# A change to a kernel

A Trainium2 kernel in raw Bass. Each change is traced through the code before it is run; then its result is given, and at the end why.

## The inputs

From the reference program:

~~~python
D_MODEL = 1024
BATCH = 1
SEQ = 1024
DEPTH = 2
DEC_BATCH = 8
DEC_SEQ = 8
PAST_LEN = 2048
PAGE_SIZE = 128
N_EVEN = (DEPTH + 1) // 2
N_ODD = DEPTH // 2
HEAD_DIM = 64
NSA_HEADS = 8
NSA_KV_HEADS = 2
NSA_GROUP = NSA_HEADS // NSA_KV_HEADS
CMP_BLOCK = 64
SEL_BLOCK = CMP_BLOCK
CMP_HIDDEN = 64
SEL_TOPK = 16
NSA_WINDOW = 512
SEL_FORCE = 1.0e4
SSM_HEADS = 8
SSM_HEAD_DIM = 64
SSM_D_INNER = SSM_HEADS * SSM_HEAD_DIM
SSM_GROUPS = 2
SSM_STATE = 128
SSM_CONV = 4
SSM_CHUNK = 128
SSM_CONV_DIM = SSM_D_INNER + 2 * SSM_GROUPS * SSM_STATE
SWA_HEADS = 16
SWA_KV_HEADS = 2
SWA_GROUP = SWA_HEADS // SWA_KV_HEADS
SWA_WINDOW = 128
FFN_HIDDEN = -(-8 * D_MODEL // (3 * 256)) * 256
Q_BLK = 128
RMS_EPS = 1e-6
NSA_WIDTH = NSA_HEADS * HEAD_DIM
NSA_KV_WIDTH = 2 * NSA_KV_HEADS * HEAD_DIM
EVEN_SPLITS = (NSA_WIDTH, NSA_KV_WIDTH, NSA_KV_WIDTH, NSA_KV_WIDTH, 3 * NSA_HEADS, SSM_D_INNER, SSM_CONV_DIM, SSM_HEADS)
EVEN_PROJ = sum(EVEN_SPLITS)
F32 = jnp.float32
~~~

The reference program's inputs, by name, type and shape:

~~~text
x_prompt: float32 [1, 1024, 1024]
x_sample: float32 [8, 8, 1024]
cache_nsa_cmp_kv: float32 [1, 160, 128, 2, 2, 64]
cache_nsa_slc_kv: float32 [1, 160, 128, 2, 2, 64]
state_nsa_win_kv: float32 [1, 8, 512, 2, 2, 64]
state_ssm: float32 [1, 8, 8, 64, 128]
state_ssm_conv: float32 [1, 8, 3, 1024]
state_swa_kv: float32 [1, 8, 128, 2, 2, 64]
page_table: int32 [8, 16]
norm_mix: float32 [2, 1024]
norm_ffn: float32 [2, 1024]
norm_final: float32 [1024]
w_in_even: float32 [1, 1024, 2848]
w_out_even: float32 [1, 1024, 1024]
cmp_pe_k: float32 [1, 64, 64]
cmp_w1_k: float32 [1, 64, 64, 64]
cmp_w2_k: float32 [1, 64, 64]
cmp_pe_v: float32 [1, 64, 64]
cmp_w1_v: float32 [1, 64, 64, 64]
cmp_w2_v: float32 [1, 64, 64]
ssm_conv_w: float32 [1, 4, 1024]
ssm_conv_b: float32 [1, 1024]
ssm_dt_bias: float32 [1, 8]
ssm_a_log: float32 [1, 8]
ssm_d: float32 [1, 8]
ssm_norm: float32 [1, 512]
w_in_odd: float32 [1, 1024, 1280]
w_out_odd: float32 [1, 1024, 1024]
swa_sinks: float32 [1, 16]
w_gate_up: float32 [2, 1024, 5632]
w_down: float32 [2, 2816, 1024]
~~~

## The kernel

This version passes the check below. Parts that the changes do not touch are left out, as marked.

~~~python
from contextlib import ExitStack
import numpy as np
import concourse.bass as bass
from concourse import mybir
F32 = mybir.dt.float32
F32R = mybir.dt.float32r
I32 = mybir.dt.int32
ALU = mybir.AluOpType
ACT = mybir.ActivationFunctionType
AX_X = mybir.AxisListType.X
P = 128
HALF = 64
D_MODEL = 1024
KC = D_MODEL // P
SEQ = 1024
NB = 8
DL = 8
TS = NB * DL
T = SEQ + TS
# ... lines 20 to 25 left out
HD = 64
G = 2
# ... lines 28 to 66 left out
def constants():
# ... lines 68 to 71 left out
    s0, s1 = slopes(G * R0), slopes(G * R1)
# ... lines 73 to 95 left out
    dn = t[:, None, None] - (j % DL)[None, None]
# ... lines 97 to 107 left out
    dn = t[:, None, None] - (j % DL)[None, None]
# ... lines 109 to 135 left out
        self.engine, self.sem, self.n = engine, sem, 0
# ... lines 137 to 140 left out
def build(nc, d, const):
    ctx = ExitStack()
    with ctx:
# ... lines 144 to 146 left out
        def sem(name):
            if name not in sems:
                sems[name] = ctx.enter_context(nc.semaphore(name))
            return sems[name]
        x0, h0, kv0, q0, z0, b0, w0 = 0, 8704, 17408, 24536, 28888, 33240, 42160
# ... lines 152 to 165 left out
        def at(start, *shape, parts=P):
            size = int(np.prod(shape))
            v = arena[0:parts, start:start + size]
            if len(shape) == 2:
                v = v.rearrange("p (a b) -> p a b", a=shape[0])
            if len(shape) == 3:
                v = v.rearrange("p (a b c) -> p a b c", a=shape[0], b=shape[1])
            if len(shape) == 4:
                v = v.rearrange("p (a b c e) -> p a b c e", a=shape[0], b=shape[1], c=shape[2])
            return v
# ... lines 176 to 189 left out
        ident = sb("ident", [P, P])
# ... lines 191 to 208 left out
        small = sb("small", [P, 64])
        ps = ctx.enter_context(nc.psum_tensor("ps", [P, 8, 512], F32))
# ... lines 211 to 318 left out
        CONV_W, CONV_B = 44, 76
# ... lines 320 to 333 left out
        cst = sqr[:].rearrange("p a b -> p (a b)")
# ... lines 335 to 364 left out
        def load(e, name, after=None):
# ... lines 366 to 380 left out
        def setup_dve(dve, E):
# ... lines 382 to 384 left out
            nc.vector.tensor_copy(sinkx.rearrange("p (h t) -> p h t", t=DL),
                                  row24[0:1, 0:16].unsqueeze(2).to_broadcast([1, 16, DL])).then_inc(sem("sinkx_set"), 1)
# ... lines 387 to 507 left out
        def norm_act(act, E, N):
# ... lines 509 to 514 left out
            nc.scalar.activation(rs_flat, rs_flat, ACT.Exp, scale=-0.5).then_inc(sem("norm_rstd"), 1)
            if N["split"]:
                for c in range(N["n"]):
                    act.wait_ge(sem("norm_raw"), E.after("norm_raw") + 1)
                    nc.scalar.copy(h_hi[c][:], h_raw[:, c]).then_inc(sem("norm_hi"), 1)
        def norm_dve(dve, E, N):
            v = nc.vector
            for c in range(1, N["n"], 2):
                dve.wait_ge(sem("norm_sq"), E.after("norm_sq", 2) + 2)
                v.tensor_tensor(N["sq"](c), N["sq"](c), N["sq"](c - 1), ALU.add).then_inc(sem("norm_pair"), 1)
# ... lines 525 to 628 left out
        def prep_act(act, E):
# ... lines 630 to 634 left out
            nc.scalar.activation(hv[1], hv[1], ACT.Exp, scale=-1.0).then_inc(sem("exp_dt"), 1)
        def prep_dve(dve, E):
# ... lines 637 to 660 left out
            v.tensor_tensor_scan(acum, hv[5], hv[0], 0.0, ALU.mult, ALU.add).then_inc(sem("dt_done"), 1)
# ... lines 662 to 696 left out
        def conv_act(act, E):
            act.wait_ge(sem("conv_stored"), 32)
            for c in range(XC):
                for out, taps in conv_taps(c):
                    i = nc.scalar.activation(out, taps[0], ACT.Identity, scale=cols[:, CONV_W + c:CONV_W + c + 1],
                                             bias=cols[:, CONV_B + c:CONV_B + c + 1])
# ... lines 703 to 723 left out
        def ssm_pe(pe, E):
            loaded(pe, "ssm_in")
            for c in range(NT):
# ... lines 727 to 730 left out
                for j in range(4):
                    nc.tensor.transpose(ps[0:n, 0, j * P:(j + 1) * P], xc[:, j, t], ident[:])
                for g in range(G):
                    nc.tensor.transpose(ps[0:n, 1, g * P:(g + 1) * P], xc[:, 4 + g, t], ident[:])
                    nc.tensor.matmul(ps[0:n, 2, g * P:g * P + n], xc[:, 4 + g, t], xc[:, 6 + g, t], start=True, stop=True)
                if c == PT:
                    nc.tensor.matmul(ps[0:TS, 1, 256:264], last_tok, dtok[0:TS, PT, 8:16], start=True, stop=True)
                    for h in range(SH):
                        j = h // 2
                        nc.tensor.matmul(ps[h % 2 * HD:(h % 2 + 1) * HD, 1, 272 + 8 * j:280 + 8 * j],
                                         ident[0:SH, h:h + 1].to_broadcast([SH, HD]),
                                         acum[:, SEQ + DL - 1:T:DL], start=True, stop=True)
                for h in range(SH):
                    mm = nc.tensor.matmul(ps[:, 3 + h // 4, (h % 4) * n:(h % 4 + 1) * n],
                                          ident[0:SH, h:h + 1].to_broadcast([SH, P]), acum[:, t], start=True, stop=True)
# ... lines 746 to 759 left out
                if c == PT - 1:
                    pe.wait_ge(sem("ssm_post_out"), PT)
                    for j in range(4):
                        mm = nc.tensor.transpose(ps[:, 5, j * P:(j + 1) * P], m_st[:, 2 * j:2 * j + 2], ident[:])
# ... lines 764 to 769 left out
            for b in range(NB + 1):
                if b < NB:
                    for j in range(4):
                        mm = nc.tensor.transpose(ps[:, 5 + 2 * (b % 2), j * P:(j + 1) * P], s0_in[:, b, j], ident[:])
# ... lines 774 to 790 left out
        def ssm_dve(dve, E):
            v, ch = nc.vector, E.chain
            loaded(dve, "ssm_in")
            for c in range(NT):
# ... lines 795 to 798 left out
                v.tensor_tensor(m_xdt[0:n], ps[0:n, 0].rearrange("p (h e) -> p h e", h=SH),
                                dtok[0:n, c, 0:8].unsqueeze(2).to_broadcast([n, SH, HD]), ALU.mult)
                if c == PT:
                    v.tensor_tensor(small[0:n, 0:8], ps[0:n, 1, 256:264], dtok[0:n, c, 8:16], ALU.subtract)
                v.tensor_tensor(m_cb[0:n, :, 0:n], ps[0:n, 2, 0:256].rearrange("p (g t) -> p g t", g=G)[:, :, 0:n],
                                (causal if c < PT else causal8).unsqueeze(1).to_broadcast([n, G, n]), ALU.mult)
                for g in range(G):
                    ac = ps[0:n, 3 + g, 0:4 * n].rearrange("p (h t) -> p h t", h=4)
                    dt = dtok[0:n, c, 8 + 4 * g:12 + 4 * g]
                    if c < PT:
                        v.tensor_tensor(small[0:n, 4 * g:4 * g + 4], ac[:, :, n - 1], dt, ALU.subtract)
                    i = v.tensor_tensor(m_seg[0:n, 4 * g:4 * g + 4, 0:n], ac, dt.unsqueeze(2).to_broadcast([n, 4, n]),
# ... lines 811 to 815 left out
                v.tensor_tensor(m_xw[0:n], m_xdt[0:n], small[0:n, 0:8].unsqueeze(2).to_broadcast([n, SH, HD]), ALU.mult)
                if c < PT:
                    ch(v.tensor_copy(small[:, 16:24], m_eac[:, :, n - 1]))
                for g in range(G):
                    e = m_eac[:, 4 * g:4 * g + 4, 0:n]
                    v.tensor_tensor(e, e, xc[:, 6 + g, t].unsqueeze(1).to_broadcast([P, 4, n]), ALU.mult)
                dve.wait_ge(sem("ssm_l"), c + 1)
                for g in range(G):
                    e = m_seg[0:n, 4 * g:4 * g + 4, 0:n]
                    i = v.tensor_tensor(e, e, m_cb[0:n, g, 0:n].unsqueeze(1).to_broadcast([n, 4, n]), ALU.mult)
# ... lines 826 to 831 left out
                else:
                    ch(v.tensor_tensor(m_st[:], m_st[:], small[:, 16:24].unsqueeze(2).to_broadcast([P, SH, HD]), ALU.mult))
                    v.tensor_tensor(m_st[:], m_st[:], ps[:, 5].rearrange("p (h e) -> p h e", h=SH), ALU.add)
                y = m_xdt[:].rearrange("p h e -> p (h e)").rearrange("p (j t) -> p j t", j=4)
                for j in range(4):
                    i = v.scalar_tensor_tensor(out=y[:, j], in0=xc[:, j, t], scalar=d_col[:, j:j + 1],
                                               in1=ps[:, 6, j * P:(j + 1) * P], op0=ALU.mult, op1=ALU.add)
# ... lines 839 to 843 left out
            t = slice(SEQ, T)
            dve.wait_ge(sem("s0t_used"), NB)
            y = m_cb[:].rearrange("p g t -> p (g t)").rearrange("p (j t) -> p j t", j=4)
            for j in range(4):
                i = v.scalar_tensor_tensor(out=y[:, j], in0=xc[:, j, t], scalar=d_col[:, j:j + 1],
                                           in1=ps[:, 6, j * TS:(j + 1) * TS], op0=ALU.mult, op1=ALU.add)
            ch(i)
            v.tensor_tensor(zT[:, :, t], zT[:, :, t], y, ALU.mult)
            for g in range(G):
                i = v.tensor_tensor(m_bd[g], m_bt[0:TS, g].unsqueeze(1).to_broadcast([TS, NB, SN]),
                                    own_seq.unsqueeze(2).to_broadcast([TS, NB, SN]), ALU.mult)
            i.then_inc(sem("bd_ready"), 1)
            for j in range(4):
                dve.wait_ge(sem("s_new_mm"), j + 1)
                for b in range(NB):
                    i = v.scalar_tensor_tensor(out=s0_in[:, b, j], in0=s0_in[:, b, j],
                                               scalar=small[:, 32 + 8 * j + b:33 + 8 * j + b],
                                               in1=ps[:, 2 * (j % 2) + b // 4, (b % 4) * SN:(b % 4 + 1) * SN],
                                               op0=ALU.mult, op1=ALU.add)
                i.then_inc(sem("s_new"), 1)
        def ssm_act(act, E):
            for c in range(NT):
                n = tile_n(c)
                act.wait_ge(sem("ssm_seg"), c + 1)
                if c == PT:
                    nc.scalar.activation(small[:, 32:64], ps[:, 1, 272:304], ACT.Exp)
                nc.scalar.copy(m_bt[0:n], ps[0:n, 1, 0:256].rearrange("p (g e) -> p g e", g=G))
                for g in range(G):
                    i = nc.scalar.activation(m_eac[:, 4 * g:4 * g + 4, 0:n],
                                             ps[:, 3 + g, 0:4 * n].rearrange("p (h t) -> p h t", h=4), ACT.Exp)
                i.then_inc(sem("ssm_act"), 1)
                nc.scalar.activation(small[0:n, 0:8], small[0:n, 0:8], ACT.Exp).then_inc(sem("ssm_de"), 1)
                act.wait_ge(sem("ssm_min"), c + 1)
                nc.scalar.activation(m_seg[0:n, :, 0:n], m_seg[0:n, :, 0:n], ACT.Exp).then_inc(sem("ssm_l"), 1)
            act.wait_ge(sem("ssm_fin_stored"), 16)
            for b in range(NB):
# ... lines 880 to 882 left out
                nc.scalar.copy(s0t, ps[:, 5 + 2 * (b % 2)]).then_inc(sem("s0t_ready"), 1)
# ... lines 884 to 900 left out
        hid_p = small[:, 0:32].rearrange("p (k n) -> p k n", k=2)
        kcp, vcp = cst[:, 0:PCB], cst[:, 128:256]
        cm, cden = cst[:, 256:320], cst[:, 320:384]
# ... lines 904 to 913 left out
        def cmp_pe(pe, E):
# ... lines 915 to 931 left out
            nc.tensor.transpose(ps[:, 3, 0:P], vcp, ident[:]).then_inc(sem("cmp_mm"), 1)
# ... lines 933 to 941 left out
            for i in range(PT):
                mm = nc.tensor.transpose(ps[:, 6 + i // 4, (i % 4) * P:(i % 4 + 1) * P], sc[:, i], ident[:])
            mm.then_inc(sem("cmp_mm"), 1)
        def cmp_act(act, E):
            for kv in range(2):
                act.wait_ge(sem("w1c_used"), kv + 1)
                nc.scalar.activation(hid_p[:, kv], ps[:, kv, 0:PT * G], ACT.Gelu_apprx_tanh, bias=peb[:, kv:kv + 1])\
                    .then_inc(sem("hid_p"), 1)
            act.wait_ge(sem("cmp_s"), 1)
            nc.scalar.activation(sc, sc, ACT.Exp).then_inc(sem("cmp_e"), 1)
        def cmp_dve(dve, E):
# ... lines 953 to 961 left out
            v.tensor_tensor(vbd, ps[:, 3, 0:P].unsqueeze(1).to_broadcast([P, R0, P]), cmp_diag, ALU.mult)
            dve.wait_ge(sem("cmp_mm"), 3)
            for g in range(G):
                s5, b5 = (x.rearrange("p i (r g n) -> p i r g n", r=R0, g=G)[:, :, :, g] for x in (sc, bias_cmp))
                i = v.tensor_tensor(s5, ps[:, 4 + g].rearrange("p (i r n) -> p i r n", i=PT, r=R0), b5, ALU.add)
# ... lines 967 to 970 left out
            v.tensor_tensor(s3, s3, cm.unsqueeze(2).to_broadcast([P, 64, PCB]), ALU.subtract).then_inc(sem("cmp_s"), 1)
            dve.wait_ge(sem("cmp_e"), 1)
            ch(v.tensor_reduce(cden, s3, AX_X, ALU.add))
            ch(v.tensor_scalar(cden, cden, 1e-30, None, ALU.max))
            ch(v.reciprocal(cden, cden))
# ... lines 976 to 979 left out
            v.tensor_tensor(s3, s3, cden.unsqueeze(2).to_broadcast([P, 64, PCB]), ALU.mult).then_inc(sem("cmp_p"), 1)
# ... lines 981 to 983 left out
        kS, kW = at(h0, 1, T)[:, 0], at(h0 + T, 1, T)[:, 0]
        bias_s = at(h0 + 2 * T, G, SEQ)
        bias_w = at(h0 + 2 * T + 2048, G, WIN0 + P)
        sp3 = [at(h0 + 2 * T + 3328 + k * 1024, 1, 1024)[:, 0] for k in range(3)]
# ... lines 988 to 991 left out
        negm, den8, scal = small[:, 0:4], small[:, 8:16], small[:, 16:24]
        loads["bias_in"] = [(bias_s, const["bias_slc"]), (bias_w, const["bias_win"])]
        UNITS = [(r, i, g, br) for r in range(R0) for i in range(PT) for g in range(G) for br in range(2)]
# ... lines 995 to 1004 left out
        def attn_pe(pe, E):
            for k, (dst0, col) in enumerate(((0, 256), (3, 512))):
                for i in range(NT):
                    n = tile_n(i)
                    mm = nc.tensor.transpose(ps[:, dst0 + i // 4, (i % 4) * P:(i % 4) * P + n],
                                             kvt[0:n, i, col:col + P], ident[0:n, 0:n])
# ... lines 1011 to 1013 left out
            n_units = len(UNITS)
            for step in range(n_units + 5):
                if step < n_units:
# ... lines 1017 to 1028 left out
                if 2 <= step < n_units + 2:
                    u = step - 2
                    pe.wait_ge(sem("at_exp"), u + 1)
                    for k in range(first_group[u], first_group[u + 1]):
# ... lines 1033 to 1035 left out
                        for b in range(n):
                            mm = nc.tensor.transpose(ps[:, 4 + k % 2, b * P:(b + 1) * P],
                                                     sp3[u % 3][:, (j + b) * P:(j + b + 1) * P], ident[:])
                        mm.then_inc(sem("at_tr"), 1)
                if 3 <= step < n_units + 3:
# ... lines 1041 to 1056 left out
                if step >= 8 and step % 4 == 0:
                    ri = step // 4 - 2
                    pe.wait_ge(sem("at_o"), ri + 1)
                    nc.tensor.transpose(ps[:, 6 + ri % 2, 384:512], ob[ri % 2].rearrange("p g e -> p (g e)"), ident[:])\
                        .then_inc(sem("at_ot"), 1)
        def copy_groups(e, copy, u, which):
            for k in range(first_group[u], first_group[u + 1]):
                _, j, n = groups[k]
                if k % 2 == which:
# ... lines 1066 to 1068 left out
                    copy(pt2[u % 2][:, j:j + n], ps[:, 4 + k % 2, 0:n * P].rearrange("p (j t) -> p j t", j=n))\
                        .then_inc(sem(f"at_copied{which}"), 1)
        def attn_dve(dve, E):
            v, ch = nc.vector, E.chain
            dve.wait_ge(sem("kt_tr"), 1)
            v.tensor_copy(kS[:], ps[:, 0:3].rearrange("p b c -> p (b c)")[:, 0:T]).then_inc(sem("kt_s"), 1)
            loaded(dve, "bias_in")
            n_units = len(UNITS)
            def finish(ri):
# ... lines 1078 to 1080 left out
                ch(v.reciprocal(scal[:, s:s + 4], den8[:, s:s + 4]))
# ... lines 1082 to 1088 left out
                for br in range(2):
                    for g in range(G):
                        k = g * 2 + br
                        ins = v.scalar_tensor_tensor(out=o[:, g], in0=bank[:, k * HD:(k + 1) * HD],
                                                     scalar=scal[:, s + k:s + k + 1], in1=o[:, g],
                                                     op0=ALU.mult, op1=ALU.add)
# ... lines 1095 to 1097 left out
            for step in range(n_units + 5):
                if step < n_units:
# ... lines 1100 to 1105 left out
                    bias = (bias_s, bias_w)[br]
# ... lines 1107 to 1111 left out
                    v.tensor_tensor_reduce(sp3[u % 3][:, 0:n],
                                           ps[:, 2 * (u % 2):2 * (u % 2) + 2].rearrange("p b c -> p (b c)")[:, 0:n],
                                           bias[:, g, bias.shape[2] - n:], -1.0, -NEG, ALU.add, ALU.min,
                                           negm[:, u % 4:u % 4 + 1]).then_inc(sem("at_scored"), 1)
                if 2 <= step < n_units + 2:
                    copy_groups(dve, v.tensor_copy, step - 2, 0)
                if step >= 7 and step % 4 == 3 and step // 4 - 1 < n_units // 4:
# ... lines 1119 to 1126 left out
        def attn_act(act, E):
            act.wait_ge(sem("kt_tr"), 2)
            nc.scalar.copy(kW, ps[:, 3:6].rearrange("p b c -> p (b c)")[:, 0:T]).then_inc(sem("kt_w"), 1)
            n_units = len(UNITS)
            def out(ri):
                r, i = UNITS[4 * ri][:2]
                act.wait_ge(sem("at_ot"), ri + 1)
                nc.scalar.copy(oN[:, r, toks(i)], ps[:, 6 + ri % 2, 384:512]).then_inc(sem("at_oT"), 1)
            for step in range(n_units + 5):
                if step < n_units:
# ... lines 1137 to 1142 left out
                    nc.scalar.activation(sp3[u % 3][:, 0:n], sp3[u % 3][:, 0:n], ACT.Exp, scale=-1.0,
                                         bias=negm[:, u % 4:u % 4 + 1], accum_out=den8[:, s:s + 1])\
                        .then_inc(sem("at_exp"), 1)
                if 2 <= step < n_units + 2:
                    copy_groups(act, nc.scalar.copy, step - 2, 1)
                if step >= 9 and step % 4 == 1:
                    out(step // 4 - 2)
            out(n_units // 4 - 1)
# ... lines 1151 to 1153 left out
        kts, ktw = at(kv0, NPAGE, P), at(kv0 + 2048, 4, P)
        rw = [at(kv0 + 2560 + s * 1024, 4, 256) for s in range(2)]
        dec_cmp, dec_blk = at(kv0 + 4608, 1, NCB)[:, 0], at(kv0 + 4640, 1, NCB)[:, 0]
        dec_off, dec_new = at(kv0 + 4672, 1, BLK)[:, 0], at(kv0 + 4736, NB // 2, TS)
        over, tok_rows = at(kv0 + 4992, 1, P)[:, 0], at(kv0 + 5120, NB // 2, P, parts=TS)
        pick, dec_win = at(kv0 + 5632, 1, 24)[:, 0], at(kv0 + 5656, 1, WIN0)[:, 0]
        pts, ptw = at(q0, NPAGE, P), at(q0 + 2048, 4, P)
        dw = at(q0 + 2560, 1, WIN0 + TS)[:, 0]
        earlier = at(q0 + 3136, 1, NCB * NCB)[:, 0]
        imp, selb = at(q0 + 4160, NB // 2, NCB), at(after_s, NB // 2, NCB + 1)
# ... lines 1164 to 1193 left out
        def dec_pe(pe, E):
# ... lines 1195 to 1214 left out
            for bp in range(NB // 2):
                for b2 in range(2):
# ... lines 1217 to 1219 left out
                    for j in range(5):
                        bank = group(k)
                        k += 1
                        for i in range(4):
                            src = rs[b][:, 4 * j + i, 0:P] if j < 4 else rw[b2][:, i, 0:P]
                            mm = nc.tensor.transpose(bank[:, i * P:(i + 1) * P], src, ident[:])
# ... lines 1226 to 1240 left out
                for j in range(6):
                    bank = group(k)
                    k += 1
                    if j < 5:
                        for i in range(4):
                            src = ds[:, 8 * j + 2 * i:8 * j + 2 * i + 2].rearrange("p a b -> p (a b)") if j < 4 \
                                else dw[:, i * P:(i + 1) * P]
                            mm = nc.tensor.transpose(bank[:, i * P:(i + 1) * P], src, ident[:])
                    else:
                        nc.tensor.transpose(bank[0:TS, 0:P], ds[:, NCB], ident[:])
                        nc.tensor.transpose(bank[0:TS, P:2 * P], dw[:, WIN0:], ident[:])
                        mm = nc.tensor.transpose(bank[0:NCB, 2 * P:3 * P], pc[:, bp], ident[:])
# ... lines 1253 to 1266 left out
        def dec_copies(e, copy, which, kinds, bp, b=None):
            for k, (kind, gp, gb, j) in enumerate(dgroups):
# ... lines 1269 to 1277 left out
                if kind == "k":
                    i = copy(kts[:, 4 * j:4 * j + 4], b4)
                elif kind == "kw":
                    i = copy(ktw, b4)
                elif kind == "p":
                    i = copy(pts[:, 4 * j:4 * j + 4], b4)
                elif kind == "pw":
                    i = copy(ptw, b4)
                else:
                    copy(ptx[:, 0:2], b4[0:TS, 0:2])
                    i = copy(ptx[0:NCB, 2], bank[0:NCB, 2 * P:3 * P])
                i.then_inc(sem(f"dt_cp{which}"), 1)
        def dec_act(act, E):
            act.wait_ge(sem("dt_cs"), 1)
            nc.scalar.activation(pc, pc, ACT.Exp).then_inc(sem("dt_ce"), 1)
            for bp in range(NB // 2):
                dec_copies(act, nc.scalar.copy, 1, ("k", "kw"), bp)
                act.wait_ge(sem("dt_ms"), bp + 1)
                nc.scalar.activation(ds, ds, ACT.Exp, scale=-1.0, bias=small[:, 0:1], accum_out=small[:, 2:3])
                act.wait_ge(sem("dt_mw"), bp + 1)
                nc.scalar.activation(dw, dw, ACT.Exp, bias=small[:, 1:2], accum_out=small[:, 3:4])\
                    .then_inc(sem("dt_e"), 1)
                dec_copies(act, nc.scalar.copy, 1, ("p", "pw", "px"), bp)
        def dec_dve(dve, E):
# ... lines 1302 to 1304 left out
            m4, d4 = small[:, 8:12], small[:, 12:16]
            gp = ra.rearrange("p a b -> p (a b)")[:, 0:96].rearrange("p (b n) -> p b n", b=4)
            ch(v.tensor_tensor(gp, ps[:, 1, 0:96].rearrange("p (b n) -> p b n", b=4),
                               pick.unsqueeze(1).to_broadcast([P, 4, 24]), ALU.mult))
            ch(v.tensor_reduce(grow, gp.rearrange("p b (h k) -> p b k h", k=3), AX_X, ALU.add))
            ch(v.tensor_tensor(pc, ps[:, 0, 0:P].rearrange("p (b n) -> p b n", b=4),
                               dec_cmp.unsqueeze(1).to_broadcast([P, 4, NCB]), ALU.add))
            ch(v.tensor_reduce(m4, pc, AX_X, ALU.max))
            v.tensor_tensor(pc, pc, m4.unsqueeze(2).to_broadcast([P, 4, NCB]), ALU.subtract).then_inc(sem("dt_cs"), 1)
            dve.wait_ge(sem("dt_ce"), 1)
            ch(v.tensor_reduce(d4, pc, AX_X, ALU.add))
            ch(v.reciprocal(d4, d4))
            v.tensor_tensor(pc, pc, d4.unsqueeze(2).to_broadcast([P, 4, NCB]), ALU.mult).then_inc(sem("dt_pc"), 1)
            dve.wait_ge(sem("dt_c"), 2)
            ch(v.tensor_copy(imp, ps[:, 2, 0:P].rearrange("p (b n) -> p b n", b=4)))
            for bp in range(NB // 2):
                other = imp[:, bp].unsqueeze(1).to_broadcast([P, NCB, NCB])
                this = imp[:, bp].unsqueeze(2).to_broadcast([P, NCB, NCB])
# ... lines 1323 to 1325 left out
                ch(v.tensor_tensor(ra, ra, rb, ALU.add))
                ch(v.tensor_reduce(selb[:, bp, 0:NCB], ra, AX_X, ALU.add))
            s = selb[:, :, 0:NCB]
            ch(v.tensor_scalar(s, s, TOPK - 1.5, -NEG, ALU.is_lt, ALU.mult))
            ch(v.tensor_scalar(s, s, NEG, None, ALU.add))
            v.tensor_tensor(s, s, dec_blk.unsqueeze(1).to_broadcast([P, 4, NCB]), ALU.add)
            v.memset(selb[:, :, NCB:], 0.0)
            ch(v.tensor_tensor(pc, pc, grow[:, :, 0:1].to_broadcast([P, 4, NCB]), ALU.mult))
            v.tensor_copy(small[:, 16:17], small[:, 8:9]).then_inc(sem("dt_sel"), 1)
            for bp in range(NB // 2):
                dec_copies(dve, v.tensor_copy, 0, ("k", "kw"), bp)
                dve.wait_ge(sem("dt_qk"), 2 * bp + 2)
                v.tensor_tensor(ds[:, 0:NCB], ps[:, 0:4].rearrange("p a (b c) -> p (a b) c", c=BLK),
                                dec_off.unsqueeze(1).to_broadcast([P, NCB, BLK]), ALU.add)
                v.tensor_tensor(ds[:, NCB], ps[:, 5, 0:TS], dec_new[:, bp], ALU.add)
                v.tensor_tensor(dw[:, 0:WIN0], ps[:, 4], dec_win, ALU.add)
                ch(v.tensor_tensor(dw[:, WIN0:], ps[:, 5, TS:2 * TS], dec_new[:, bp], ALU.add))
                v.tensor_tensor_reduce(ds, ds, selb[:, bp].unsqueeze(2).to_broadcast([P, NCB + 1, BLK]), -1.0, -NEG,
                                       ALU.add, ALU.min, small[:, 0:1]).then_inc(sem("dt_ms"), 1)
                ch(v.tensor_reduce(small[:, 1:2], dw, AX_X, ALU.max))
                v.tensor_scalar(small[:, 1:2], small[:, 1:2], -1.0, None, ALU.mult).then_inc(sem("dt_mw"), 1)
                dve.wait_ge(sem("dt_e"), bp + 1)
                ch(v.reciprocal(small[:, 4:6], small[:, 2:4]))
                ch(v.tensor_tensor(small[:, 4:6], small[:, 4:6], grow[:, bp, 1:3], ALU.mult))
                v.tensor_scalar(ds, ds, small[:, 4:5], None, ALU.mult)
                v.tensor_scalar(dw, dw, small[:, 5:6], None, ALU.mult).then_inc(sem("dt_p"), 1)
# ... lines 1352 to 1368 left out
        def residual_dve(dve, E):
            for u in range(KC):
                E.unit_wait(u % 2)
                for j, (a, b) in enumerate(SPLIT):
                    i = nc.vector.tensor_tensor(xT[:, u, a:b], xT[:, u, a:b], ps[:, 3 * (u % 2) + j, 0:b - a], ALU.add)
# ... lines 1374 to 1421 left out
        def ffn_act(act, E):
            for f, e in FGROUPS:
                for k in range(f, e):
# ... lines 1425 to 1430 left out
                    nc.scalar.copy(a_hi[k - f][:], a_raw[:, k - f]).then_inc(sem("hidden_hi"), 1)
# ... lines 1432 to 1438 left out
                    dve.wait_ge(unit_free[0], E.seen[0])
                    h = a_raw[:, k - f]
                    for j, (a, b) in enumerate(SPLIT):
                        i = v.tensor_tensor(h[:, a:b], h[:, a:b], ps[:, 3 + j, 0:b - a], ALU.mult)
                    i.then_inc(unit_free[1], 1)
                    dve.wait_ge(sem("hidden_hi"), E.after("hidden") + 1)
                    v.tensor_tensor(a_lo[k - f][:], h, f32(a_hi[k - f][:]), ALU.subtract).then_inc(sem("hidden_split"), 1)
                residual_dve(dve, E)
        oT1 = xc
        def proj1_pe(pe, E):
            token_major_pe(pe, E, [256])
            for rp in range(4):
                w = E.next_panel()
                for s in range(2):
                    mm = dense_unit(pe, E, s, range(KC), lambda n: w[:, n, s * P:(s + 1) * P], lambda k: hT[:, k])
                    mm.then_inc(unit_ready[s], 1)
                E.free_panel(unit_ready[1], E.seen[1])
        def proj1_out(E, ns, which, scaled, copy):
            token_major_out(E, ns, copy, which, [256], kvt1)
            for r in range(R1):
                if r % 2 != which:
                    E.pass_unit(r % 2)
                    continue
                E.unit_wait(which)
                for j, (a, b) in enumerate(SPLIT):
# ... lines 1464 to 1477 stand in the diff
                mm = nc.tensor.transpose(ps[:, i // 4, (i % 4) * P:(i % 4) * P + n], kvt1[0:n, i, 0:P], ident[0:n, 0:n])
            mm.then_inc(sem("kt1_tr"), 1)
            pe.wait_ge(sem("kt1"), 1)
            n_units = len(U1)
            for step in range(n_units + 4):
                if step < n_units:
                    r, i2 = U1[step]
                    if step >= 2:
                        pe.wait_ge(sem("sw_scored"), step - 1)
                    for k in range(4):
                        i, g = 2 * i2 + k // 2, k % 2
                        half = slice(g * HD, (g + 1) * HD)
                        o = P if i == 0 else 0
                        c = (k // 2) * 2 * P
                        mm = nc.tensor.matmul(ps[:, 2 * (step % 2) + g, c + o:c + 2 * P],
# ... lines 1493 to 1500 stand in the diff
                        if u:
                            pe.wait_ge(sem(f"sw_copied{ii}"), u)
                        for k in range(4):
                            g, j = k // 2, k % 2
# ... lines 1505 to 1514 stand in the diff
                    if u >= 2:
                        pe.wait_ge(sem("sw_oT"), u - 1)
                    for k in range(4):
                        i, g = 2 * i2 + k // 2, k % 2
                        js = (1,) if i == 0 else (0, 1)
                        for j in js:
                            mm = nc.tensor.matmul(ps[:, 6 + u % 2, k * HD:(k + 1) * HD], pt1[u % 2][:, (k // 2) * 4 + g * 2 + j],
# ... lines 1522 to 1529 stand in the diff
                                                 o1[u % 2][:, 2 * ii:2 * ii + 2].rearrange("p g e -> p (g e)"), ident[:])
                    mm.then_inc(sem("sw_ot"), 1)
        def swa_copy(e, copy, u, ii):
            e.wait_ge(sem("sw_tr"), 2 * u + ii + 1)
            if u >= 2:
                e.wait_ge(sem("sw_pv"), u - 1)
            src = ps[:, 4 + ii].rearrange("p (k t) -> p k t", k=4)
            dst = pt1[u % 2][:, 4 * ii:4 * ii + 4]
            if U1[u][1] == 0 and ii == 0:
                src, dst = src[:, 1::2], dst[:, 1::2]
            copy(dst, src).then_inc(sem(f"sw_copied{ii}"), 1)
        def swa_dve(dve, E):
            v, ch = nc.vector, E.chain
            dve.wait_ge(sem("kt1_tr"), 1)
# ... lines 1544 to 1557 stand in the diff
                    if i2:
                        i = v.tensor_tensor(s4, b4, bias.unsqueeze(2).to_broadcast([P, 2, 2, 2 * P]), ALU.add)
                    else:
                        v.memset(s4[:, :, 0, 0:P], NEG)
                        v.tensor_tensor(s4[:, :, 1], b4[:, :, 1], bias, ALU.add)
# ... lines 1563 to 1613 stand in the diff
        sd1 = at(kv0 + 4352, NB, WIN1 + TS)
        pd1, pn1 = at(z0, NB, P), at(z0 + 1024, NB, P, parts=TS)
        new1 = at(z0 + 2048, NB, TS)
        loads["dec1_in"] = [(raw1, d["state_swa_kv"][0].rearrange("b p a g e -> p b (a g e)")), (buf1, const["swa_buf"])]
        loads["new1_in"] = [(new1, const["swa_new"])]
        def swa_dec_pe(pe, E):
            loaded(pe, "dec1_in")
            for b in range(NB):
                mm = nc.tensor.transpose(ps[:, b // 4, (b % 4) * P:(b % 4 + 1) * P], raw1[:, b, 0:P], ident[:])
            mm.then_inc(sem("sd_mm"), 1)
            pe.wait_ge(sem("sd_k"), 1)
            for b in range(NB):
                nc.tensor.matmul(ps[:, 2 + b // 4, (b % 4) * P:(b % 4 + 1) * P], qbd1[:, b], kb1[:, b], start=True, stop=True)
                mm = nc.tensor.matmul(ps[:, 4, b * TS:(b + 1) * TS], qbd1[:, b], kT1[:, SEQ:], start=True, stop=True)
            mm.then_inc(sem("sd_mm"), 1)
            pe.wait_ge(sem("sd_p"), 1)
            for b in range(NB):
                nc.tensor.transpose(ps[:, 5 + b // 4, (b % 4) * P:(b % 4 + 1) * P], sd1[:, b, 0:P], ident[:])
                mm = nc.tensor.transpose(ps[0:TS, 7 * (1 - b // 4), (b % 4) * P:(b % 4 + 1) * P], sd1[:, b, P:], ident[:])
            mm.then_inc(sem("sd_mm"), 1)
            pe.wait_ge(sem("sd_pt"), 1)
            pe.wait_ge(sem("sd_pn"), 1)
            for b in range(NB):
                out = ps[:, 2 + b // 4, (b % 4) * P:(b % 4 + 1) * P]
                nc.tensor.matmul(out, raw1[:, b, P:], pd1[:, b], start=True, stop=False)
                mm = nc.tensor.matmul(out, kvt1[0:TS, PT, P:], pn1[:, b], start=False, stop=True)
            mm.then_inc(sem("sd_mm"), 1)
        def swa_dec_act(act, E):
            act.wait_ge(sem("sd_s"), 1)
            nc.scalar.activation(sd1, sd1, ACT.Exp)
            nc.scalar.activation(small[:, 8:16], small[:, 8:16], ACT.Exp).then_inc(sem("sd_e"), 1)
            act.wait_ge(sem("sd_mm"), 3)
            for k in range(2):
                i = nc.scalar.copy(pn1[:, 4 * k:4 * k + 4], ps[0:TS, 7 * (1 - k)].rearrange("p (b t) -> p b t", b=4))
            i.then_inc(sem("sd_pn"), 1)
        def swa_dec_dve(dve, E):
# ... lines 1650 to 1662 left out
            for k in range(2):
                v.tensor_tensor(sd1[:, 4 * k:4 * k + 4, 0:P], ps[:, 2 + k].rearrange("p (b t) -> p b t", b=4),
                                buf1.unsqueeze(1).to_broadcast([P, 4, P]), ALU.add)
            ch(v.tensor_tensor(sd1[:, :, P:], ps[:, 4].rearrange("p (b t) -> p b t", b=NB), new1, ALU.add))
            m, es, dn = small[:, 0:8], small[:, 8:16], small[:, 16:24]
            ch(v.tensor_reduce(m, sd1, AX_X, ALU.max))
            ch(v.tensor_scalar(m, m, sink_col[:], None, ALU.max))
            v.tensor_scalar(es, m, -1.0, sink_col[:], ALU.mult, ALU.add)
            v.tensor_tensor(sd1, sd1, m.unsqueeze(2).to_broadcast([P, NB, WIN1 + TS]), ALU.subtract)\
                .then_inc(sem("sd_s"), 1)
            dve.wait_ge(sem("sd_e"), 1)
            ch(v.tensor_reduce(dn, sd1, AX_X, ALU.add))
            ch(v.tensor_tensor(dn, dn, es, ALU.add))
            ch(v.reciprocal(dn, dn))
            v.tensor_tensor(sd1, sd1, dn.unsqueeze(2).to_broadcast([P, NB, WIN1 + TS]), ALU.mult).then_inc(sem("sd_p"), 1)
# ... lines 1678 to 1692 left out
        yo = [at(kv0 + s * D_MODEL, D_MODEL, 1)[:, :, 0] for s in range(2)]
        def store_pe(pe, E):
            for i in range(NT):
# ... lines 1696 to 1699 left out
                for c in range(KC):
                    if i == 0:
                        normed(pe, E, c)
                    mm = nc.tensor.transpose(ps[0:n, 2 * (i % 2) + c // 4, (c % 4) * P:(c % 4 + 1) * P],
                                             hT[:, c, toks(i)], ident[:])
                mm.then_inc(sem("y_tr"), 1)
        def store_copy(e, copy, which):
            for i in range(NT):
# ... lines 1708 to 1711 left out
                copy(yo[i % 2][0:n, which * 512:(which + 1) * 512], ps[0:n, 2 * (i % 2) + which])\
# ... lines 1713 to 1752 left out
        def _(act):
            E = Engine(act, nc.scalar, "act")
            body = {"setup": setup_act, "cache": cache_act, "load": load_act, "proj0": proj0_act, "prep": prep_act,
                    "conv": conv_act, "ssm": ssm_act, "cmp": cmp_act, "attn": attn_act, "dec": dec_act,
                    "ffn0": ffn_act, "ffn1": ffn_act, "swa": swa_act, "swa_dec": swa_dec_act,
                    "proj1": lambda e, E: proj1_out(E, nc.scalar, 0, nc.scalar.mul, nc.scalar.copy),
                    "store": lambda e, E: store_copy(e, nc.scalar.copy, 1)}
# ... lines 1760 to 1856 left out
~~~

## The check

Each version is built for the chip and then run in the instruction-level simulator with its race detector on. The run must end, and the outputs must be finite and agree with the reference within bounds. A version can fail by a data race, a semaphore race, a deadlock, NaN or inf, wrong values, a read of memory that it has not written, or a refusal by the build. The simulator fills memory that was never written with NaN and refuses most reads of bytes that still belong to an earlier tile.

## Change 1, to the kernel above

~~~diff
--- before.py
+++ after.py
@@ -1464,14 +1464,13 @@
                     i = scaled(qT1[:, r, a:b], ps[:, 3 * which + j, 0:b - a], HD ** -0.5)
                 i.then_inc(unit_free[which], 1)
         bias1 = at(z0, R1 * G, 2 * P)
-        s1 = [at(kv0 + 2304 + k * 1024, 4, 2 * P) for k in range(2)]
+        s1 = [at(s, 4, 2 * P) for s in (kv0 + 2304, kv0 + 3328, q0 + T + 2176)]
         pt1 = [at(kv0 + 4352 + k * 1024, 8, P) for k in range(2)]
         o1 = [at(kv0 + 6400 + k * 256, 4, HD) for k in range(2)]
         loads["bias1_in"] = [(bias1, const["bias_swa"])]
         U1 = [(r, i2) for r in range(R1) for i2 in range(PT // 2)]
-        neg1 = [small[:, 16 * k:16 * k + 4] for k in range(2)]
-        sink1 = [small[:, 16 * k + 4:16 * k + 8] for k in range(2)]
-        den1 = [small[:, 16 * k + 8:16 * k + 12] for k in range(2)]
+        neg1 = [small[:, 16 * k:16 * k + 4] for k in range(3)]
+        sink1 = [small[:, 16 * k + 4:16 * k + 8] for k in range(3)]
         def swa_pe(pe, E):
             for i in range(NT):
                 n = tile_n(i)
@@ -1493,8 +1492,8 @@
                                               qT1[half, r, toks(i)], kT1[half, (i - 1) * P + o:(i + 1) * P],
                                               start=True, stop=True)
                     mm.then_inc(sem("sw_qk"), 1)
-                if 1 <= step < n_units + 1:
-                    u = step - 1
+                if 2 <= step < n_units + 2:
+                    u = step - 2
                     r, i2 = U1[u]
                     pe.wait_ge(sem("sw_exp"), u + 1)
                     for ii in range(2):
@@ -1505,10 +1504,10 @@
                             if i2 == 0 and ii == 0 and j == 0:
                                 continue
                             mm = nc.tensor.transpose(ps[:, 4 + ii, k * P:(k + 1) * P],
-                                                     s1[u % 2][:, 2 * g + ii, j * P:(j + 1) * P], ident[:])
+                                                     s1[u % 3][:, 2 * g + ii, j * P:(j + 1) * P], ident[:])
                         mm.then_inc(sem("sw_tr"), 1)
-                if 2 <= step < n_units + 2:
-                    u = step - 2
+                if 3 <= step < n_units + 3:
+                    u = step - 3
                     r, i2 = U1[u]
                     for ii in range(2):
                         pe.wait_ge(sem(f"sw_copied{ii}"), u + 1)
@@ -1522,8 +1521,8 @@
                                                   kvt1[:, i - 1 + j, P + g * HD:P + (g + 1) * HD],
                                                   start=j == js[0], stop=j == 1)
                     mm.then_inc(sem("sw_pv"), 1)
-                if 3 <= step < n_units + 3:
-                    u = step - 3
+                if 4 <= step:
+                    u = step - 4
                     pe.wait_ge(sem("sw_o"), u + 1)
                     for ii in range(2):
                         mm = nc.tensor.transpose(ps[:, 6 + u % 2, 256 + ii * P:256 + (ii + 1) * P],
@@ -1544,14 +1543,29 @@
             v.tensor_copy(kT1, ps[:, 0:3].rearrange("p b c -> p (b c)")[:, 0:T]).then_inc(sem("kt1"), 1)
             loaded(dve, "bias1_in")
             n_units = len(U1)
-            for step in range(n_units + 3):
+            for step in range(n_units + 4):
+                if 4 <= step:
+                    u = step - 4
+                    dve.wait_ge(sem("sw_pv"), u + 1)
+                    dve.wait_ge(sem("sw_den"), u + 1)
+                    dn = den6[u % 6]
+                    ch(v.tensor_tensor(dn[:, 0:4], dn[:, 0:4], dn[:, 4:8], ALU.add))
+                    ch(v.reciprocal(dn[:, 0:4], dn[:, 0:4]))
+                    if u >= 2:
+                        dve.wait_ge(sem("sw_ot"), u - 1)
+                    v.tensor_tensor(o1[u % 2].rearrange("p (i g) e -> p i g e", i=2),
+                                    ps[:, 6 + u % 2, 0:256].rearrange("p (i g e) -> p i g e", i=2, g=G),
+                                    dn[:, 0:4].rearrange("p (g i) -> p i g", g=G).unsqueeze(3)
+                                    .to_broadcast([P, 2, 2, HD]), ALU.mult).then_inc(sem("sw_o"), 1)
+                if 3 <= step < n_units + 3:
+                    swa_copy(dve, v.tensor_copy, step - 3, 0)
                 if step < n_units:
                     u = step
                     r, i2 = U1[u]
-                    s, bk = s1[u % 2], ps[:, 2 * (u % 2):2 * (u % 2) + 2]
+                    s, bk = s1[u % 3], ps[:, 2 * (u % 2):2 * (u % 2) + 2]
                     dve.wait_ge(sem("sw_qk"), u + 1)
-                    if u >= 2:
-                        dve.wait_ge(sem("sw_tr"), 2 * u - 2)
+                    if u >= 3:
+                        dve.wait_ge(sem("sw_tr"), 2 * u - 4)
                     bias = bias1[:, 2 * r:2 * r + 2]
                     s4 = s.rearrange("p (g i) c -> p g i c", g=2)
                     b4 = bk.rearrange("p g (i c) -> p g i c", i=2)
@@ -1563,51 +1577,36 @@
                         i = v.tensor_tensor(s4[:, :, 0, P:], b4[:, :, 0, P:], bias[:, :, P:], ALU.add)
                     i.then_inc(sem("sw_scored"), 1)
                     dve.wait_ge(sem("sw_scored"), u + 1)
-                    ng, sk = neg1[u % 2], sink1[u % 2]
+                    ng, sk = neg1[u % 3], sink1[u % 3]
                     ch(v.tensor_reduce(ng, s, AX_X, ALU.max))
                     sr = sinks[:, r].unsqueeze(2).to_broadcast([P, 2, 2])
                     g4 = ng.rearrange("p (g i) -> p g i", g=2)
                     ch(v.tensor_tensor(g4, g4, sr, ALU.max))
                     v.tensor_tensor(sk.rearrange("p (g i) -> p g i", g=2), sr, g4, ALU.subtract)
                     v.tensor_scalar(ng, ng, -1.0, None, ALU.mult).then_inc(sem("sw_m"), 1)
-                if 1 <= step < n_units + 1:
-                    swa_copy(dve, v.tensor_copy, step - 1, 0)
-                if 3 <= step < n_units + 3:
-                    u = step - 3
-                    dve.wait_ge(sem("sw_pv"), u + 1)
-                    dve.wait_ge(sem("sw_den"), u + 1)
-                    dn = den3[u % 3]
-                    ch(v.tensor_tensor(dn[:, 0:4], dn[:, 0:4], dn[:, 4:8], ALU.add))
-                    ch(v.reciprocal(dn[:, 0:4], dn[:, 0:4]))
-                    if u >= 2:
-                        dve.wait_ge(sem("sw_ot"), u - 1)
-                    v.tensor_tensor(o1[u % 2].rearrange("p (i g) e -> p i g e", i=2),
-                                    ps[:, 6 + u % 2, 0:256].rearrange("p (i g e) -> p i g e", i=2, g=G),
-                                    dn[:, 0:4].rearrange("p (g i) -> p i g", g=G).unsqueeze(3)
-                                    .to_broadcast([P, 2, 2, HD]), ALU.mult).then_inc(sem("sw_o"), 1)
-        den3 = [cst[:, 8 * k:8 * k + 8] for k in range(3)]
+        den6 = [cst[:, 8 * k:8 * k + 8] for k in range(6)]
         def swa_act(act, E):
             n_units = len(U1)
-            for step in range(n_units + 4):
-                if step < n_units:
-                    u = step
-                    act.wait_ge(sem("sw_m"), u + 1)
-                    if u >= 3:
-                        act.wait_ge(sem("sw_o"), u - 2)
-                    dn = den3[u % 3]
-                    nc.scalar.activation(dn[:, 4:8], sink1[u % 2], ACT.Exp).then_inc(sem("sw_den"), 1)
-                    for k in range(4):
-                        i = nc.scalar.activation(s1[u % 2][:, k], s1[u % 2][:, k], ACT.Exp,
-                                                 bias=neg1[u % 2][:, k:k + 1], accum_out=dn[:, k:k + 1])
-                    i.then_inc(sem("sw_exp"), 1)
-                if 1 <= step < n_units + 1:
-                    swa_copy(act, nc.scalar.copy, step - 1, 1)
-                if 4 <= step:
-                    u = step - 4
+            for step in range(n_units + 5):
+                if 3 <= step < n_units + 3:
+                    swa_copy(act, nc.scalar.copy, step - 3, 1)
+                if 5 <= step:
+                    u = step - 5
                     r, i2 = U1[u]
                     act.wait_ge(sem("sw_ot"), u + 1)
                     nc.scalar.copy(oT1[:, r, 256 * i2:256 * (i2 + 1)], ps[:, 6 + u % 2, 256:512])\
                         .then_inc(sem("sw_oT"), 1)
+                if step < n_units:
+                    u = step
+                    act.wait_ge(sem("sw_m"), u + 1)
+                    if u >= 6:
+                        act.wait_ge(sem("sw_o"), u - 5)
+                    dn = den6[u % 6]
+                    nc.scalar.activation(dn[:, 4:8], sink1[u % 3], ACT.Exp).then_inc(sem("sw_den"), 1)
+                    for k in range(4):
+                        i = nc.scalar.activation(s1[u % 3][:, k], s1[u % 3][:, k], ACT.Exp,
+                                                 bias=neg1[u % 3][:, k:k + 1], accum_out=dn[:, k:k + 1])
+                    i.then_inc(sem("sw_exp"), 1)
         raw1 = at(q0 + T, NB, 256)
         buf1 = at(q0 + T + 2048, 1, WIN1)[:, 0]
         qbd1, kb1 = at(kv0 + 2304, NB, P), at(kv0 + 3328, NB, P)
~~~

### Trace

1. Diff in order.
 - `s1` gets a third buffer at `q0 + T + 2176`. `neg1` and `sink1` get three slots of `small`. `den1` goes.
 - PE: transposes move from lag 1 to 2 and read `s1[u % 3]`. PV moves to lag 3 (banks 6/7) and the output transpose to lag 4.
 - DVE: the loop runs n_units+4 steps in the order finish (lag 4), copy (lag 3), score. The score's wait becomes `sw_tr >= 2u-4`.
 - `den3` becomes `den6`, which is `cst` columns 0:48.
 - ACT: the loop runs n_units+5 steps in the order copy (lag 3), out (lag 5), exp. The `sw_o` guard becomes u-5.

2. Space of the third score buffer. q0 = 24536 and T = 1024 + 64 = 1088, so it starts at 24536 + 1088 + 2176 = 27800. It holds 4·256 = 1024 columns and ends at 28824, below z0 = 28888, where `bias1` starts. Below it, `raw1` covers q0+T for 2048 columns. `buf1` covers WIN1 columns from q0+T+2048. `sd1` is `WIN1 + TS` wide with `P:` paired with TS, so WIN1 = 128 and `buf1` ends exactly at 27800. Early decode loads therefore miss it. The places of `kT1` and `qT1` are left out. `raw1` starting at q0+T fits a `kT1` of T columns at q0, but that is not printed.

3. Small slots. `neg1[2]` is 32:36 and `sink1[2]` is 36:40 of 64 columns. Slot 0 uses 0:8 and slot 1 uses 16:24, so nothing overlaps. The printed users of 32:64 are in the layer-0 ssm. `den6` ends at column 48 of `cst`, which is a view of `sqr`, already used at 0:24 in this phase.

4. Unit count: R1 = 16/2 = 8 and PT//2 = 4, so n_units = 32. PE steps are 0..35: transposes reach unit 31 at step 33, PV at 34, output transpose at 35. DVE: copy 31 at step 34, finish 31 at 35. ACT runs 0..36: copy 31 at 34, out 31 at 36. Every lag drains, and the unbounded `4 <= step` and `5 <= step` both end at unit 31.

5. First trips. PE steps 0 and 1 only score. DVE scores 0 and 1 release PE step 2 through `sw_scored >= 1`. PE then transposes unit 0 after `sw_exp >= 1`, raising `sw_tr` to 2. DVE step 3 has no finish. Copy 0 needs `sw_tr >= 1`, then score 3 needs `sw_qk >= 4` and `sw_tr >= 2`. PE step 3 scores after `sw_scored >= 2`, so score 3 can go. PE's transposes of unit 1 need `sw_copied0 >= 1` and `sw_copied1 >= 1`. Both copies come at step 3 ahead of that engine's score or exp. No cycle here.

6. Middle trip, s = 10.
 - DVE: finish 6 needs `sw_pv >= 7` (PE step 9), and `sw_ot >= 5` (PE step 8). Copy 7 needs `sw_tr >= 15` (PE step 9). Score 10 needs `sw_qk >= 11`, the head of PE step 10, and `sw_tr >= 16`, unit 7 at PE step 9.
 - PE step 9 needs: `sw_scored >= 8`, `sw_exp >= 8`, copies of unit 6 (DVE and ACT step 9), `sw_oT >= 5` (out 4 at ACT step 9), and `sw_o >= 6` (finish 5 at DVE step 9). Transposes of unit 7 and PV of unit 6 both rest on copy 6.
 - ACT step 9: copy 6 needs `sw_tr >= 14` (PE step 8), out 4 needs `sw_ot >= 5` (PE step 8), and exp 9 comes after both.
 Each wait points to an earlier step or an earlier place in the same step, so moving finish and copy ahead of score does not deadlock.

7. Last trips. PE step 34 runs PV 31 after both copies of 31, which need only `sw_tr` 63 and 64 from step 33. Finish 31 at DVE 35 waits `sw_pv >= 32`. PE 35 waits `sw_o >= 32`, and ACT 36 waits `sw_ot >= 32`. All counts are reached.

8. Can score u overwrite `s1[u % 3]` while unit u-3 is still read? Unit u-3's second increment of `sw_tr` makes 2(u-3)+2 = 2u-4, the exact new value. PE issued those transposes after `sw_exp >= u-2`, so ACT's reads of `neg1[u % 3]` and its in-place exp are finished. The sink read precedes those exps on ACT, whose queue the Trainium skill's TensorE and PSUM pages call strict FIFO. The last exp's increment comes behind it. The `neg1` and `sink1` rewrite falls after the same wait.

9. `den6`: ACT at unit u waits `sw_o >= u-5`, which is finish u-6, the prior user of slot u % 6. That finish's last read of `dn` carries the increment. At u = 6 this is `sw_o >= 1`, made at DVE step 4; ACT 6 cannot block it. Finish reads `dn[:, 0:4]` after `sw_pv >= u+1`, and PE reached that PV after `sw_exp >= u+1`. `sw_den` covers columns 4:8.

10. PSUM must be kept apart between engines by bank and quadrant, here by whole bank, since these operands span all 128 partitions. Bank 6+u%2: PV u, then DVE finish u after `sw_pv`, output transpose u after `sw_o`, ACT out u after `sw_ot`, then PV u+2 after `sw_oT >= u+1`. PE writes only the other bank between PV u and output transpose u. Banks 4 and 5 are each read by one engine and rewritten after `sw_copied{ii} >= u`. Banks 0..3 are rewritten only after `sw_scored >= u-1`. The four stages never meet in a bank.

11. `pt1[u % 2]`: copy u waits `sw_pv >= u-1`, which is PV u-2. `o1[u % 2]`: finish u waits `sw_ot >= u-1`, transpose u-2. Two slots remain enough at the longer lags.

12. Unwritten bytes: slot 2 first serves unit 2, with i2 = 2, where the whole tile is written. Units with i2 = 0 memset the masked quarter. For them the ii = 0 copy takes `1::2` and PV takes js = (1,), so the untouched transposes are unread.

13. Moved blocks on DVE: the add and reciprocal keep `ch`, the copy touches `pt1`, and score ends with `ng`. No new neighbour reads a predecessor's result. On ACT the out copy and the exp share no bytes. The removed `den1` has no printed reader left.

14. Next phase: `qbd1`, `kb1` and `sd1` cover old `s1` and `pt1` places. PE enters it after output transpose 31, so a write behind `sd_mm` is safe; the deciding DVE lines are left out. DVE itself has passed `sw_pv >= 32`, so PE's reads of `s1` and `pt1` are over.

15. Weighing: no printed line gives a race, a cycle or a wrong slot. The riskiest new access is the write of `s1[2]` at 27800. Its ends clear `buf1` and `bias1`, and its reuse is closed by `dve.wait_ge(sem("sw_tr"), 2 * u - 4)`. An unseen tenant of those columns remains the residual doubt. The forecast is a pass.

Verdict before the run: it passes the check (chance of passing: 88 in 100).

### Result

The version passed the check.

## Why change 1 passed

A near version deadlocked:

~~~text
DeadlockException: Deadlock detected!
simulate(): machine quiescent with 14 timeline(s) still parked — deadlock:
  Core 0: PE is stuck at I-10896 (Matmult, kernel.py:1528): sw_o (Sem200) is 32 and must be >= 33. Everything found on this core that adds to it has run; DVE I-22127 (TensorTensor, kernel.py:1556) is the last in program order.
  Core 0: DVE is stuck at I-22130 (Memset, kernel.py:1650): stage_end (Sem100) is 55 and must be >= 56. PL I-22832 (Drain, just before kernel.py:1398) would add 1, but PL is stuck at it; 16 more instructions would add to it.
[cut]
~~~

From that version to this one:

~~~diff
--- before.py
+++ after.py
@@ -1479,5 +1479,5 @@
             pe.wait_ge(sem("kt1"), 1)
             n_units = len(U1)
-            for step in range(n_units + 5):
+            for step in range(n_units + 4):
                 if step < n_units:
                     r, i2 = U1[step]
~~~

The output transpose on PE is the easiest place to break. Its old guard, `if 3 <= step < n_units + 3`, carried an upper bound. The new one, `if 4 <= step:`, has none, so only the loop header `for step in range(n_units + 4):` keeps `u = step - 4` inside the units. With 32 units the steps run 0 to 35 and the last `u` is 31. Its `pe.wait_ge(sem("sw_o"), u + 1)` asks for 32. The DVE loop has the same length, and its finish block adds one to `sw_o` for each of units 0 to 31, 32 in all.

The near version differs only in `range(n_units + 5)` on PE. Step 36 then gives `u = 32` and a wait for 33. The message says so: PE is stuck at a Matmult because `sw_o` "is 32 and must be >= 33", and everything that adds to it has run. The DVE stop at `stage_end` is likely a consequence of PE never leaving the phase.

The rule comes from the code and the message: a wait must not ask for more increments than everything that adds to its semaphore makes in all.

For reuse of the score buffers, `dve.wait_ge(sem("sw_tr"), 2 * u - 4)` is exactly the second transpose increment of unit u-3.

The trace in hindsight. The forecast was right. Step 4 decided it: it ran the unbounded guard against the loop length and found unit 31 last; step 7 matched the waits of 32.

Step 7 is false where it says the copies of unit 31 "need only `sw_tr` 63 and 64": `swa_copy` also waits `sw_pv >= u - 1`, here 30, which the PV of unit 29 supplies at PE step 32. Step 5 says "DVE scores 0 and 1 release PE step 2"; `sw_scored >= 1` needs score 0 alone. Neither changes the outcome.

Steps 2 and 14 left doubts on unprinted lines, the places of `kT1` and `qT1` and the DVE decode lines. The pass shows no fault there under the simulator; a chip was not run.

To carry over. When a change deepens a software pipeline and drops a stage guard's upper bound, compute the last unit from that engine's loop length and compare its wait with the total increments made by everything that adds to its semaphore.
